# A change to a kernel

A Trainium2 kernel in raw Bass. Each change is traced through the code before it is run; then its result is given, and at the end why.

## The inputs

From the reference program:

~~~python
D_MODEL = 1024
BATCH = 1
SEQ = 256
DEPTH = 2
CHUNK = 64
N_HEADS = 16
N_KV_HEADS = 4
HEAD_DIM = 64
GROUP = N_HEADS // N_KV_HEADS
ATTN_WIDTH = N_HEADS * HEAD_DIM
KV_WIDTH = N_KV_HEADS * HEAD_DIM
WINDOW = 128
WINDOW_CHUNKS = WINDOW // CHUNK
ROPE_THETA = 10000.0
LRU_WIDTH = D_MODEL
LRU_BLOCKS = 16
LRU_BLOCK_DIM = LRU_WIDTH // LRU_BLOCKS
CONV_WIDTH = 4
LRU_C = 8.0
D_FF = ((8 * D_MODEL // 3 + 255) // 256) * 256
IN_WIDTH = 2 * LRU_WIDTH + ATTN_WIDTH + 2 * KV_WIDTH + 2 * D_MODEL
EPS = 1e-6
NEG_INF = -1e30
kernel_name = "hawk_swa_sink_parallel_hybrid"
_drawn_inputs = setup_inputs
def setup_inputs(seed: int = 0) -> dict:
    key = jax.random.key(seed)
    ks = jax.random.split(key, 24)
    f32 = jnp.float32
    def nrm(k, shape, fan_in):
        return jax.random.normal(k, shape, f32) * (fan_in ** -0.5)
    def gain(k):
        return 1.0 + 0.02 * jax.random.normal(k, (DEPTH, D_MODEL), f32)
    x = jax.random.normal(ks[0], (BATCH, SEQ, D_MODEL), f32)
    start = jax.random.randint(ks[1], (BATCH,), 0, 1024, dtype=jnp.int32) * CHUNK
    positions = start[:, None] + jnp.arange(SEQ, dtype=jnp.int32)[None, :]
    a0 = jax.random.uniform(ks[2], (DEPTH, LRU_WIDTH), f32, 0.9, 0.999)
    u0 = a0 ** (1.0 / LRU_C)
    lru_lambda = jnp.log(u0) - jnp.log1p(-u0)
    return {
        "x": x,
        "positions": positions,
        "pre_mix_g": gain(ks[3]),
        "w_in": nrm(ks[4], (DEPTH, D_MODEL, IN_WIDTH), D_MODEL),
        "conv_w": nrm(ks[5], (DEPTH, CONV_WIDTH, LRU_WIDTH), CONV_WIDTH),
        "conv_b": 0.01 * jax.random.normal(ks[6], (DEPTH, LRU_WIDTH), f32),
        "lru_wa": nrm(ks[7], (DEPTH, LRU_BLOCKS, LRU_BLOCK_DIM, LRU_BLOCK_DIM), LRU_BLOCK_DIM),
        "lru_ba": 0.01 * jax.random.normal(ks[8], (DEPTH, LRU_BLOCKS, LRU_BLOCK_DIM), f32),
        "lru_wx": nrm(ks[9], (DEPTH, LRU_BLOCKS, LRU_BLOCK_DIM, LRU_BLOCK_DIM), LRU_BLOCK_DIM),
        "lru_bx": 0.01 * jax.random.normal(ks[10], (DEPTH, LRU_BLOCKS, LRU_BLOCK_DIM), f32),
        "lru_lambda": lru_lambda,
        "attn_sinks": 0.5 * jax.random.normal(ks[11], (DEPTH, N_HEADS), f32),
        "w_pa": nrm(ks[12], (DEPTH, LRU_WIDTH, D_MODEL), LRU_WIDTH),
        "w_pb": nrm(ks[13], (DEPTH, ATTN_WIDTH, D_MODEL), ATTN_WIDTH),
        "w_o": nrm(ks[14], (DEPTH, D_MODEL, D_MODEL), D_MODEL),
        "post_mix_g": gain(ks[15]),
        "pre_ffn_g": gain(ks[16]),
        "w_ffn_gate": nrm(ks[17], (DEPTH, D_MODEL, D_FF), D_MODEL),
        "w_ffn_up": nrm(ks[18], (DEPTH, D_MODEL, D_FF), D_MODEL),
        "w_ffn_down": nrm(ks[19], (DEPTH, D_FF, D_MODEL), D_FF),
        "post_ffn_g": gain(ks[20]),
    }
def setup_inputs(seed=0):
    import zlib
    import numpy as np
    out = dict(_drawn_inputs(seed))
    spreads = {}
    factors = {'lru_ba': 23.346, 'lru_bx': 8.0, 'attn_sinks': 8.0, 'post_ffn_g': 3.559}
    for name, (base, spread) in spreads.items():
        noise = np.random.default_rng([zlib.crc32(name.encode()), seed]).standard_normal(out[name].shape)
        drawn = base * np.exp(spread * noise) if base else spread * noise
        out[name] = __import__('jax').numpy.asarray(drawn.astype(out[name].dtype))
    for name, factor in factors.items():
        out[name] = (out[name] * factor).astype(out[name].dtype)
    return out
~~~

## The kernel

This version passes the check below. Parts that the changes do not touch are left out, as marked.

~~~python
from contextlib import ExitStack
import numpy as np
import concourse.bass as bass
from concourse import mybir
P = 128
F32 = mybir.dt.float32
F32R = mybir.dt.float32r
I32 = mybir.dt.int32
ALU = mybir.AluOpType
ACT = mybir.ActivationFunctionType
AX = mybir.AxisListType
HEAD_DIM = 64
CHUNK = 64
# ... lines 14 to 19 left out
RAW = 3
RING = 4
PANEL = 2048
class Signal:
    def __init__(self, sem, per_layer, start=0):
        self.sem, self.per_layer, self.start = sem, per_layer, start
    def at(self, layer, n):
        assert 1 <= n <= self.per_layer
        return self.sem, layer * self.per_layer + (self.start + n)
def panel_plan(groups):
    plan = [("kv", 0), ("kv", 1), ("q0", 0), ("q0", 1)]
# ... lines 31 to 44 stand in the diff
    uses = four("xn") + [("u", 0), ("u", 1), ("u", 2), ("gates", 0), ("gates", 1), ("u", 3)]
    uses += [("gates", 2), ("gates", 3)] + [("gates", c) for c in range(4, 8)] + four("gate_a")
    uses += four("gelu") + four("gate_b")
    uses += [("pv", 0), ("pv", 1), ("pa", 0), ("pa", 1), ("pv", 2), ("pv", 3)]
# ... lines 49 to 58 stand in the diff
    _, S, D = x.shape
    DEPTH = w_in.shape[0]
    NT = S // P
    KD = D // P
    GROUPS = w_ffn_gate.shape[2] // 512
    TAIL_COL = 512 * GROUPS
    NH = attn_sinks.shape[1]
    NC = S // CHUNK
    CW = conv_w.shape[1]
    assert (S, D, NT, KD, NH, NC, CW) == (256, 1024, 2, 8, 16, 4, 4)
    assert w_ffn_gate.shape[2] == TAIL_COL + 256
    PLAN = panel_plan(GROUPS)
    NPAN = len(PLAN)
    AT = {name: n for n, name in enumerate(PLAN)}
    COL_U, COL_G, COL_Q, COL_KV, COL_GA, COL_GB = 0, 1024, 2048, 3072, 3584, 4608
    with ExitStack() as ctx:
        def sb(name, shape, dt=F32):
            return ctx.enter_context(nc.sbuf_tensor(name, shape, dt))
        def sem(name):
            return ctx.enter_context(nc.semaphore(name))
        def signal(name, per_layer, start=0):
            return Signal(sem(name), per_layer, start)
        raw = sb("weights_raw", [P, RAW, PANEL])
        w_hi = sb("weights_hi", [P, RING, PANEL], F32R)
        w_lo = sb("weights_lo", [P, RING, PANEL], F32R)
        XA = [sb(f"act_a_{s}", [P, KD, S], F32R) for s in ("hi", "lo")]
# ... lines 85 to 89 left out
        IG = sb("lru_i", [P, KD, S])
        AG = sb("lru_a", [P, KD, S])
        KTOK = sb("k_tok", [P, NT, 4, P])
        VT = sb("v_tok", [P, NT, 256])
        VS = sb("v_shifted", [P, 256])
        QT = sb("q_feat", [P, KD, S])
        KT = sb("k_feat", [P, 4, S])
        GT = sb("temps", [P, 2, 512])
# ... lines 98 to 120 left out
        half_r2 = sb("half_rstd_squared", [P, 2])
        idle = sb("unread", [P, 1])
        mhalf = sb("minus_half", [P, 1])
        sm = sb("softmax_small", [P, 4, 6, 8])
# ... lines 125 to 130 stand in the diff
            return ring[:, slot, :].rearrange("p (k f) -> p k f", k=kc)
        xn_hi, xn_lo = XA
        z_hi, z_lo = XB
        thA = QTOK
        gate_w = QT[:, 0:4, :].rearrange("p a (b d) -> p (a b) d", b=2)
# ... lines 136 to 143 stand in the diff
            return U[:, k:k + 2, CW - 1:]
        q_rows = QT[:, :, :].rearrange("p (c a) s -> p c (a s)", c=NC)
# ... lines 146 to 153 left out
            return (0, CHUNK) if c == 0 else (CHUNK * (c - 1), 2 * CHUNK)
# ... lines 155 to 161 stand in the diff
            BEFORE.append(LAST_OF.get(slot % RING))
            LAST_OF[slot % RING] = n
# ... lines 164 to 174 stand in the diff
        gate_w_loaded = signal("gate_weights_loaded", 64)
# ... lines 176 to 179 left out
        xs_done = signal("normed_tile_done", 4)
# ... lines 181 to 222 left out
        x_done = signal("x_updated", 4)
# ... lines 224 to 226 left out
        f_gate = signal("silu_done", 2 * GROUPS + 2)
        f_up = signal("ffn_product_done", 2 * GROUPS + 2)
# ... lines 229 to 232 left out
        rows_loaded, pos_loaded, sinks_loaded, history_done = (
            sem(n) for n in ("rows_loaded", "pos_loaded", "sinks_loaded", "history_done"))
# ... lines 235 to 242 left out
        ones_done, gain_row, gain_spread = (sem(n) for n in ("ones_done", "gain_row_loaded", "gain_spread"))
# ... lines 244 to 266 stand in the diff
            if DEPTH > 2:
# ... lines 268 to 271 left out
        block = ctx.enter_context(nc.Block())
# ... lines 273 to 280 stand in the diff
                        src = w[l][512 * j:512 * j + 512, TAIL_COL:TAIL_COL + 256]
                        sp.dma_start(dst[:, :, 256 * i:256 * i + 256],
                                     src.rearrange("(k p) f -> p k f", p=P)).then_inc(sig, 16)
                    return
# ... lines 285 to 290 stand in the diff
                    w, c = {"kv": (w_in, COL_KV), "q0": (w_in, COL_Q), "q1": (w_in, COL_Q + 512),
                            "gate_a": (w_in, COL_GA), "gate_b": (w_in, COL_GB), "pa": (w_pa, 0),
                            "pb": (w_pb, 0), "fg": (w_ffn_gate, 0), "fu": (w_ffn_up, 0)}[name]
                    c += 512 * (j // 2)
                    src = w[l][512 * (j % 2):512 * (j % 2) + 512, c:c + 512]
# ... lines 296 to 307 left out
            for i, part in enumerate((conv_w.rearrange("l c (k p) -> (l c k) p", p=P),
# ... lines 309 to 318 left out
                sp.dma_start(vec_rows[row:row + part.shape[0], :], part).then_inc(rows_loaded, 16)
            load(0, 2)
            sp.dma_start(pos_i[:, :], positions.rearrange("a (t p) -> p (a t)", p=P),
                         allow_slow_non_contiguous=True).then_inc(pos_loaded, 16)
# ... lines 323 to 330 stand in the diff
                            sp.wait_ge(*x_done.at(l - 1, 4))
                        for b in range(2):
                            for i, src in enumerate((lru_wa, lru_wx)):
                                sp.dma_start(gate_w[64 * b:64 * b + 64, :, 64 * i:64 * i + 64],
                                             src[l].rearrange("(k b) d e -> b d k e", b=2)[b]
                                             ).then_inc(gate_w_loaded.sem, 16)
# ... lines 337 to 350 stand in the diff
            sp.dma_start(out[0, 0:P, :], xres[:, 0, :]).then_inc(stored, 16)
            sp.wait_ge(half_updated, 1)
            sp.dma_start(out[0, P:S, 0:512], xres[:, 1, 0:512]).then_inc(stored, 16)
            sp.wait_ge(*x_done.at(DEPTH - 1, 4))
            sp.dma_start(out[0, P:S, 512:D], xres[:, 1, 512:D]).then_inc(stored, 16)
            sp.wait_ge(stored, 48)
        @block.gpsimd
        def _(pool):
# ... lines 359 to 368 left out
            def own(ins):
                steps[0] += 1
                ins.then_inc(pool_step, 1)
                pool.wait_ge(pool_step, steps[0])
# ... lines 373 to 429 left out
            def layer(l, first, last):
# ... lines 431 to 437 left out
                for m, n in enumerate(NORM_ORDER[:4] + [6, 7] if last else NORM_ORDER):
# ... lines 439 to 442 left out
                    elif last and n == 7:
                        pool.wait_ge(*ms_done.at(l, m + 1))
                        nc.gpsimd.tensor_scalar(ms_eps[:, 7:8], mean_sq[:, 7:8], mean_sq[:, 0:1], EPS,
                                                ALU.add, ALU.add).then_inc(pool_step, 1)
                        pool.wait_ge(pool_step, l * 10 + step)
                        nc.gpsimd.tensor_tensor(rstd[:, 7:8], ms_eps[:, 7:8], mhalf[:, :],
# ... lines 449 to 454 stand in the diff
            mm = nc.tensor.matmul
            def turn_x(l, first, name, t):
                for h in range(2):
                    dst = claim(l, name, 2 * t + h)
                    if h == 0:
                        pe.wait_ge(*xs_done.at(l, first // 2 + t + 1))
                    for k in range(4):
                        f = (4 * h + k) * P
# ... lines 463 to 474 stand in the diff
                spread = mm(acc[:, 2 + h, :], ones_row, GT[0:1, h, :], start=True, stop=True)
# ... lines 476 to 492 left out
            def layer(l, first, last_layer):
                def split_ready(n):
                    pe.wait_ge(*split_done.at(l, n + 1))
                def f_product(name, j, hi, lo):
                    n = AT[name, j]
                    dst = claim(l, name, j)
                    split_ready(n)
                    wh, wl = t_panel(w_hi, SLOT[n], KD), t_panel(w_lo, SLOT[n], KD)
                    for c in range(2):
                        o = dst[:, c * S:c * S + S]
                        for k in range(KD):
                            h, w = wh[:, k, c * P:c * P + P], wl[:, k, c * P:c * P + P]
                            mm(o, h, hi[:, k, :], start=k == 0, stop=False)
                            mm(o, h, lo[:, k, :], start=False, stop=False)
                            last = mm(o, w, hi[:, k, :], start=False, stop=k == KD - 1)
                    last.then_inc(panel_used.sem, 1)
# ... lines 509 to 520 left out
                def t_product(name, j, dsts, hi, lo):
                    split_ready(AT[name, j])
                    for t in range(NT):
                        last = t_panel_product(name, j, dsts[t], hi, lo, t)
                    last.then_inc(panel_used.sem, 1)
                def t_pair(name, c, hi, lo, between=None):
                    dsts = [claim(l, name, 2 * c + t)[:, :] for t in range(NT)]
                    t_product(name, 2 * c, dsts, hi, lo)
                    if between:
                        between()
                    t_product(name, 2 * c + 1, dsts, hi, lo)
                def tile_pass(t, parts, hi, lo, before_last=None, xa=None, halved=()):
                    for i, (name, j0, dst) in enumerate(parts):
                        if dst is None:
                            dst = claim(l, name, j0 + t)[:, :]
                        for j in (j0, j0 + 1):
# ... lines 537 to 541 left out
                            if t == 0 and name in halved:
                                pe.wait_ge(*head_split.at(l, j - j0 + 1))
                                t_panel_product(name, j, dst, hi, lo, t, range(2))
                                ks = range(2, 4)
# ... lines 546 to 548 left out
                            if t == NT - 1:
# ... lines 550 to 555 stand in the diff
                        for half in halves:
                            cols = slice(512 * half, 512 * half + 512)
# ... lines 558 to 626 left out
                def turn_f(c):
                    for t in range(NT):
# ... lines 629 to 635 stand in the diff
                                                       f_prod_t[:, 2 * (c % 2) + t, k * P:k * P + P], ident[:, :])
                        if nk == 4 or t == 1:
                            last.then_inc(f_turned.sem, 1)
# ... lines 639 to 711 left out
                    tile_pass(t, [("pb", 2, claim(l, "pb", 2 + t)[:, :])], xn_hi, xn_lo)
# ... lines 713 to 717 left out
                for t in range(NT):
                    for j in range(4):
# ... lines 720 to 730 left out
                        if t == NT - 1:
                            last.then_inc(panel_used.sem, 1)
                        elif j == 3:
                            last.then_inc(tile0.sem, 1)
# ... lines 735 to 752 stand in the diff
                        turn_f(GROUPS)
# ... lines 754 to 770 left out
        def _(act):
            step = [0]
            def own(ins):
                step[0] += 1
                ins.then_inc(act_step, 1)
                act.wait_ge(act_step, step[0])
            activate = nc.scalar.activation
            act.dma_start(GT[0:1, :, :].rearrange("o h f -> o (h f)"), pre_mix_g[0:1, :]).then_inc(gain_row, 16)
            def signalled(ins, sem, value):
# ... lines 780 to 787 stand in the diff
                                   accum_out=mean_sq[:, n:n + 1]), sem, value)
# ... lines 789 to 816 left out
            def layer(l, first, last_layer):
                step[0] = 0
                def done(ins, sig, n):
                    ins.then_inc(sig.sem, 1)
                def panels_hi(used):
                    for n in SPLIT_AT[used]:
                        act.wait_ge(*panel_used.at(l, used + 1))
                        split_hi(l, n)
# ... lines 825 to 834 left out
                def two(t, j):
                    return t[:, 2 * j:2 * j + 2, :]
# ... lines 837 to 931 left out
                def silu_tanh(c, t):
                    name, width = ("fg", 512) if c < GROUPS else ("fgu", 256)
                    sig, n = multiplied(name, c % GROUPS if c < GROUPS else 0, t)
                    act.wait_ge(*sig.at(l, n))
                    if c:
                        act.wait_ge(*f_gate.at(l, 2 * c + t - 1))
                    if c == 0:
                        act.wait_ge(*rstd_done.at(l, 2 + 2 * t))
# ... lines 940 to 945 stand in the diff
                            act.wait_ge(*f_turned.at(l, 2 * c + t + 1))
                            k = 4 * (c % 2)
                            done(activate(z_hi[:, k:k + 4, P * t:P * t + P], four(bank("turn_f", 2 * c + t)[:, :]),
                                          ACT.Copy, scale=2.0), f_hi_done, 2 * c + t + 1)
                    else:
                        act.wait_ge(*f_turned.at(l, 2 * c + 1))
                        k = 4 * (c % 2)
                        ps = bank("turn_f", 2 * c)[:, :].rearrange("p (t k s) -> p k t s", t=2, k=2)
                        done(activate(z_hi[:, k:k + 2, :].rearrange("p k (t s) -> p k t s", t=2), ps, ACT.Copy,
                                      scale=2.0), f_hi_done, 2 * c + 1)
                for n, (name, j) in enumerate(PLAN[:AT["down", 2 * GROUPS - 3]]):
# ... lines 957 to 973 left out
                    if (name, j) == ("wo", 3):
                        panels_hi(n - 1)
                        act.wait_ge(*panel_used.at(l, n + 1))
                        norm(3, 4, acc[:, 2:4, :].rearrange("p b f -> p (b f)"))
                        panels_hi(n)
                    if name == "fg" and j < 2:
                        silu_tanh(0, j)
# ... lines 981 to 990 stand in the diff
# ... lines 991 to 1031 left out
                    if (name, j) == ("wo", 3):
# ... lines 1033 to 1041 stand in the diff
                def next_hi(n):
                    act.wait_ge(*panel_used.at(l, LAST_OF[n] + 1))
                    split_hi(l + 1, n)
                if not last_layer:
                    act.wait_ge(*x_done.at(l, 3))
# ... lines 1047 to 1069 left out
        def _(dve):
# ... lines 1071 to 1075 left out
            def own(ins):
                count(ins)
                dve.wait_ge(dve_step, step[0])
            def signalled(ins, sem, value):
                ins.then_inc(sem, 1)
# ... lines 1081 to 1088 stand in the diff
                v.scalar_tensor_tensor(QTOK[:, t, :], xres[:, t, :], rstd[:, column:column + 1], g_pre[:, :],
                                       ALU.mult, ALU.mult).then_inc(xs_done.sem, 1)
            def xa_lo(l, first, name, t, halves=range(2)):
                for h in halves:
                    m = first + 2 * t + h + 1
                    dve.wait_ge(*xa_hi_done.at(l, m))
                    cols = slice(P * t, P * t + P)
# ... lines 1096 to 1140 left out
            def layer(l, first, last_layer):
                step[0] = 0
                def done(ins, sig, n):
                    ins.then_inc(sig.sem, 1)
                def panels_lo(used):
                    for n in SPLIT_AT[used]:
                        split_lo(l, n)
                def two(t, j):
                    return t[:, 2 * j:2 * j + 2, :]
# ... lines 1150 to 1338 left out
                    done(v.scalar_tensor_tensor(pair(GT[:, t, :]), thB(c, t), 1.0, pair(bank("pb", 2 * c + t)[:, :]),
                                                ALU.add, ALU.mult), yb_read, 2 * c + t + 1)
# ... lines 1341 to 1343 left out
                def m_lo_part(c, t):
                    dve.wait_ge(*m_hi_done.at(l, 2 * c + t + 1))
                    ks, cols = slice(4 * c, 4 * c + 4), slice(P * t, P * t + P)
                    done(v.scalar_tensor_tensor(z_lo[:, ks, cols], four(bank("turn_m", 2 * c + t)[:, :]), 0.5,
# ... lines 1348 to 1372 stand in the diff
                        for t in range(NT):
                            dve.wait_ge(*f_hi_done.at(l, 2 * c + t + 1))
                            cols = slice(P * t, P * t + P)
                            done(v.scalar_tensor_tensor(z_lo[:, k:k + 4, cols], four(bank("turn_f", 2 * c + t)[:, :]),
                                                        2.0, bits(z_hi[:, k:k + 4, cols]), ALU.mult, ALU.subtract),
                                 f_done, 2 * c + t + 1)
                        return
                    dve.wait_ge(*f_hi_done.at(l, 2 * c + 1))
                    ps = bank("turn_f", 2 * c)[:, :].rearrange("p (t k s) -> p t k s", t=2, k=2)
                    for t in range(NT):
                        cols = slice(P * t, P * t + P)
                        ins = v.scalar_tensor_tensor(z_lo[:, k:k + 2, cols], ps[:, t, :, :], 2.0,
                                                     bits(z_hi[:, k:k + 2, cols]), ALU.mult, ALU.subtract)
                        if t == 0:
                            own(ins)
                    done(ins, f_done, 2 * c + 1)
                if not first:
                    layer_vectors()
                for n, (name, j) in enumerate(PLAN[:AT["down", 2 * GROUPS - 3]]):
# ... lines 1392 to 1425 left out
                    elif name == "fg" and j % 2:
                        silu(j // 2, 0)
# ... lines 1428 to 1440 stand in the diff
                        decay_rates()
# ... lines 1442 to 1482 left out
# ... lines 1483 to 1492 stand in the diff
                if not last_layer:
# ... lines 1494 to 1512 left out
def kernel(**inputs):
# ... lines 1514 to 1517 left out
    for name in INS:
        a = np.ascontiguousarray(inputs[name])
        arrays[f"in_{name}"] = a
        args.append(nc.dram_tensor(f"in_{name}", a.shape, mybir.dt.from_np(a.dtype), kind="ExternalInput").ap())
    shape = inputs["x"].shape
    args.append(nc.dram_tensor("out_0", shape, F32, kind="ExternalOutput").ap())
# ... lines 1524 to 1526 left out
~~~

## The check

Each version is built for the chip and then run in the instruction-level simulator with its race detector on. The run must end, and the outputs must be finite and agree with the reference within bounds. A version can fail by a data race, a semaphore race, a deadlock, NaN or inf, wrong values, a read of memory that it has not written, or a refusal by the build. The simulator fills memory that was never written with NaN and refuses most reads of bytes that still belong to an earlier tile.

## Change 1, to the kernel above

~~~diff
--- before.py
+++ after.py
@@ -31,14 +31,27 @@
     plan += [("u", j) for j in range(4)] + [("q1", 0), ("q1", 1)]
     for name in ("gate_a", "gelu", "gate_b", "pa", "pb", "wo"):
         plan += [(name, j) for j in range(4)]
-    for c in range(groups):
-        plan += [("fg", 2 * c), ("fg", 2 * c + 1), ("fu", 2 * c), ("fu", 2 * c + 1)]
-        if c:
-            plan += [("down", 2 * c - 2), ("down", 2 * c - 1)]
-    plan.remove(("down", 2 * groups - 3))
-    plan += [("fgu", 0), ("fgu", 1)]
+    plan += [("fg", 0), ("fg", 1), ("fu", 0), ("fu", 1)]
+    plan += [("fg", 2), ("fg", 3), ("s", 0), ("s", 1), ("down", 0), ("s", 2), ("fg", 4), ("s", 3), ("fg", 5)]
+    plan += [("s", 4), ("s", 5), ("down", 1), ("s", 6)]
+    plan += [("fg", 6), ("fg", 7), ("s", 7), ("s", 8), ("down", 2), ("s", 9), ("down", 3), ("fg", 8), ("s", 10)]
+    plan += [("fg", 9), ("s", 11), ("down", 4), ("s", 12), ("down", 5), ("s", 13)]
+    plan += [("fgu", 0), ("fgu", 1), ("down", 6)]
     plan += [("down", j) for j in range(2 * groups - 3, 2 * groups + 1)]
     return plan
+def block_loads(plan):
+    loads = []
+    for name, j in plan:
+        if name != "s":
+            loads.append((name, j))
+        elif j % 7 == 0:
+            u = 4 * (j // 7)
+            loads += [("b", u), ("b", u + 2)]
+        elif j % 7 == 1:
+            loads.append(("b", 4 * (j // 7) + 1))
+        elif j % 7 == 2:
+            loads.append(("b", 4 * (j // 7) + 3))
+    return loads
 def work_bank_uses(groups):
     def four(name):
         return [(name, n) for n in range(4)]
@@ -49,10 +62,14 @@
     uses += [("pa", 2), ("pa", 3), ("pb", 0), ("pb", 1), ("pb", 2), ("turn_m", 0)]
     uses += [("turn_m", 1), ("pb", 3), ("turn_m", 2), ("turn_m", 3)]
     uses += [("h", 0), ("h", 1), ("fg", 0), ("fu", 0), ("h", 2), ("h", 3), ("fg", 1), ("fu", 1)]
-    for c in range(1, groups):
-        uses += [(name, 2 * d + t) for name, d in (("fg", c), ("fu", c), ("turn_f", c - 1)) for t in range(2)]
-    n = 2 * groups
-    return uses + [("fgu", 0), ("fgu", 1), ("turn_f", n - 2), ("turn_f", n - 1), ("turn_f", n)]
+    uses = [(use, k % 4) for k, use in enumerate(uses)]
+    def two(name, n, b):
+        return [((name, n), b), ((name, n + 1), b + 1)]
+    uses += two("fg", 2, 2) + two("turn_f", 0, 0) + [(("sa", 0), 0), (("sb", 0), 1), (("sd", 0), 1)] + two("fg", 4, 2)
+    uses += two("fg", 6, 2) + two("turn_f", 2, 0) + [(("sa", 1), 0), (("sb", 1), 1)] + two("turn_f", 4, 2)
+    uses += [(("sd", 1), 1)] + two("fg", 8, 2)
+    uses += two("fgu", 0, 2) + two("turn_f", 6, 0) + two("turn_f", 8, 0) + [(("turn_f", 10), 2)]
+    return uses
 def trunk(nc, x, positions, pre_mix_g, w_in, conv_w, conv_b, lru_wa, lru_ba, lru_wx, lru_bx,
           lru_lambda, attn_sinks, w_pa, w_pb, w_o, post_mix_g, pre_ffn_g, w_ffn_gate, w_ffn_up,
           w_ffn_down, post_ffn_g, out):
@@ -125,6 +142,7 @@
         with nc.sbuf_tensor("q_tok", [P, NT, D], F32) as QTOK, nc.sbuf_tensor("lru_u", [P, KD, S + CW - 1], F32) as U:
             pass
         xs_both = sb("x_sums", [P, 2, 4, 4, P], F32R)
+        xs_hi, xs_lo = xs_both[:, 0, :, :, :], xs_both[:, 1, :, :, :]
         def bits(ap):
             return ap.bitcast(F32)
         def t_panel(ring, slot, kc):
@@ -136,8 +154,16 @@
         junk = KTOK[:, :, :, :].rearrange("p t g d -> p (t g d)")
         h_lru = U[:, :, CW - 1:]
         merged = IG[:, :, :].rearrange("p (t k) s -> p t (k s)", t=NT)
-        f_th_t = IG[:, 0:4, :].rearrange("p (t k) s -> p t (k s)", t=NT)
-        f_silu_t = IG[:, 4:8, :].rearrange("p (t k) s -> p t (k s)", t=NT)
+        f_th_t = KT[:, :, :].rearrange("p (t k) s -> p t (k s)", t=NT)
+        f_silu_t = IG[:, :, :].rearrange("p (b k) s -> p b (k s)", b=4)
+        x_whole = AG[:, :, :]
+        s_first, s_third = (KTOK[:, i, :, :] for i in range(2))
+        s_second, s_fourth = (GT[:, i, :].rearrange("p (k s) -> p k s", k=4) for i in range(2))
+        p1_t, p5_t, u2_t = VT[:, :, :].rearrange("p t f -> p (t f)"), GT[:, 0, :], GT[:, 1, :]
+        def raw_slot(s):
+            if s < RAW:
+                return raw[:, s, :]
+            return (QT, AG)[s - RAW][:, :, :].rearrange("p k s -> p (k s)")
         f_prod_t = UC[:, :, :].rearrange("p (b k) s -> p b (k s)", b=4)
         def thB(c, t):
             k = 4 * t + 2 * c
@@ -155,7 +181,7 @@
         work = [ctx.enter_context(nc.psum_tensor(f"work_{b}", [P, 512], F32)) for b in range(4)]
         acc = ctx.enter_context(nc.psum_tensor("acc", [P, 4, 512], F32))
         SLOT, BEFORE, LAST_OF, slot = [], [], {}, 0
-        skips = [AT["fg", 2 * c] for c in range(2, 2 + -NPAN % RING)]
+        skips = [AT["pa", 0], AT["pb", 0], AT["fgu", 0]][:-NPAN % RING]
         for n in range(NPAN):
             slot += n in skips
             SLOT.append(slot % RING)
@@ -164,11 +190,38 @@
             slot += 1
         assert slot % RING == 0
         SPLIT_AT = {n: [m for m in range(RING, NPAN) if max(m - RING, BEFORE[m]) == n] for n in range(NPAN)}
-        LOADED, total = [], [0] * RAW
-        for n, (name, _) in enumerate(PLAN):
-            total[n % RAW] += 32 if name == "fgu" else 16
-            LOADED.append(total[n % RAW])
-        raw_loaded = [signal(f"raw_loaded_{s}", total[s]) for s in range(RAW)]
+        LOADS = block_loads(PLAN)
+        def read_last(load):
+            name, j = load
+            if name != "b":
+                return AT[load]
+            u = 7 * (j // 4)
+            return (AT["s", u + 6], AT["s", u + 3] + 1, AT["s", u + 5], AT["s", u + 4] + 1)[j % 4]
+        SLOTS = RAW + 2
+        RAW_OF, LOADED_AT, PRIOR, total, holder = {}, {}, [], [0] * SLOTS, [None] * SLOTS
+        for i, load in enumerate(LOADS):
+            free = [s for s in range(SLOTS) if holder[s] is None and
+                    (s < RAW or i >= LOADS.index(("b", 0)) + (0, 2)[s - RAW])]
+            if free:
+                s = free[0]
+            else:
+                s = min((s for s in range(SLOTS) if holder[s] is not None), key=lambda s: holder[s])
+            PRIOR.append((s, holder[s]))
+            holder[s] = read_last(load)
+            total[s] += 32 if load[0] == "fgu" else 16
+            RAW_OF[load], LOADED_AT[load] = s, total[s]
+        assert [RAW_OF[LOADS[i]] for i in range(4)] == [0, 1, 2, 0]
+        SOURCE = [(("b", 4 * (j // 7) + (0, 1, 0, 0, 3, 2, 0)[j % 7]) if name == "s" else (name, j)) for name, j in PLAN]
+        RAWS = [RAW_OF[load] for load in SOURCE]
+        LOADED = [LOADED_AT[load] for load in SOURCE]
+        SUMS = {("s", 7 * u + i): 4 * u + m for u in range(2) for i, m in ((2, 1), (3, 2), (6, 3), (5, 4))}
+        raw_loaded = [signal(f"raw_loaded_{s}", total[s]) for s in range(SLOTS)]
+        summed = signal("block_sum_done", 8)
+        xs_summed = signal("x_sum_done", 4)
+        xs_hi_done = signal("x_sum_hi_done", 4)
+        xs_split = signal("x_sum_split_done", 4)
+        s_copied = signal("unit_part_copied", 6)
+        s_added = signal("unit_part_added", 6)
         hi_done = signal("panel_hi_done", NPAN)
         split_done = signal("panel_split_done", NPAN)
         panel_used = signal("panel_used", NPAN)
@@ -244,23 +297,40 @@
         dve_step, act_step, pool_step, stored = (
             sem(n) for n in ("dve_step", "act_step", "pool_step", "stored"))
         USES = work_bank_uses(GROUPS)
-        USE = {name: n for n, name in enumerate(USES)}
+        BANK = dict(USES)
+        USED_BEFORE, holds = {}, {}
+        for use, b in USES:
+            USED_BEFORE[use] = holds.get(b)
+            holds[b] = use
+        PRODUCTS = [(0, 0), (0, 1)] + [p for c in (1, 3) for p in ((c, 0), (c + 1, 0), (c + 1, 1), (c, 1))]
+        PRODUCTS += [(GROUPS, 0), (GROUPS, 1)]
+        PRODUCT = {p: n + 1 for n, p in enumerate(PRODUCTS)}
         FREED_BY = {"xn": (xa_done, 0), "u": (u_done, 0), "gates": (gates_done, 0),
                     "gelu": (g_read, 0), "gate_a": (gate_th, 0), "gate_b": (gate_th, 4),
                     "pv": (o_done, 0), "pa": (ya_read, 0), "pb": (yb_read, 0), "turn_m": (m_lo_done, 0),
                     "h": (xa_done, 4), "fg": (f_gate, 0), "fu": (f_up, 0), "fgu": (f_up, 2 * GROUPS),
                     "turn_f": (f_done, 0)}
+        def freed_by(use):
+            name, n = use
+            if name == "sa":
+                return f_up, PRODUCT[2 * n + 1, 1]
+            if name in ("sb", "sd"):
+                return s_added, 3 * n + (1 if name == "sb" else 2)
+            sig, first = FREED_BY[name]
+            return sig, first + n + 1
         def bank(name, n):
             if name == "turn":
                 return acc[:, 2 + n % 2, :]
-            return work[USE[name, n] % 4]
+            return work[BANK[name, n]]
         def multiplied(name, c, t):
             first = {("kv", 0): 1, ("q0", 0): 2, ("pb", 1): 3, ("fg", 0): 5, ("fu", 0): 6}.get((name, c))
             if t == 0 and first:
                 return tile0, first
             return panel_used, AT[name, 2 * c + 1] + 1
+        UP_AT = {1: (1, 0), 4: (2, 0), 5: (2, 1), 6: (1, 1)}
         SCORES_AT = [("gelu", 0), ("gelu", 2), ("gate_b", 0), ("gate_b", 2)]
         SOFTMAX_AT = [("gelu", 1), ("gelu", 3), ("gate_b", 1), ("gate_b", 3)]
+        TURNED_AT = {("fg", 2): 0, ("fg", 6): 1, ("s", 8): 2, ("fgu", 0): 3, ("fgu", 1): 4}
         NORM_ORDER = [2, 3, 4, 5, 6, 0, 7, 1]
         def for_layers(eng, layer):
             layer(0, True, DEPTH == 1)
@@ -273,8 +343,8 @@
         @block.sync
         def _(sp):
             def load(l, n):
-                name, j = PLAN[n]
-                sig, slot = raw_loaded[n % RAW].sem, raw[:, n % RAW, :]
+                name, j = LOADS[n]
+                sig, slot = raw_loaded[RAW_OF[name, j]].sem, raw_slot(RAW_OF[name, j])
                 if name == "fgu":
                     dst = slot.rearrange("p (k f) -> p k f", k=4)
                     for i, w in enumerate((w_ffn_gate, w_ffn_up)):
@@ -285,6 +355,9 @@
                 if name in ("u", "gelu"):
                     c = {"u": COL_U, "gelu": COL_G}[name] + 256 * j
                     src = w_in[l][:, c:c + 256]
+                elif name == "b":
+                    c = 512 * (2 * (j // 4) + 1 + (j % 4) // 2)
+                    src = w_ffn_up[l][512 * (j % 2):512 * (j % 2) + 512, c:c + 512]
                 elif name in ("wo", "down"):
                     src = (w_o if name == "wo" else w_ffn_down)[l][256 * j:256 * j + 256, :]
                 else:
@@ -323,8 +396,14 @@
             sp.dma_start(sink_rows[:, :, :], attn_sinks.rearrange("l h -> (l h)").partition_broadcast(P)
                          .rearrange("p (l h) -> p l h", l=DEPTH)).then_inc(sinks_loaded, 16)
             def layer(l, first, last):
-                for n in range(RAW, NPAN):
-                    sp.wait_ge(*split_done.at(l, n - RAW + 1))
+                for n in range(RAW, len(LOADS)):
+                    slot, last_read = PRIOR[n]
+                    if last_read is not None:
+                        sp.wait_ge(*split_done.at(l, last_read + 1))
+                    elif slot == RAW:
+                        sp.wait_ge(*x_done.at(l, 2))
+                    else:
+                        sp.wait_ge(*xs_summed.at(l, 4))
                     load(l, n)
                     if n == RAW:
                         if not first:
@@ -337,14 +416,15 @@
                     if n == 4 + RING + RAW:
                         sp.dma_start(g_pre[:, :], pre_ffn_g[l].partition_broadcast(P)).then_inc(pre_loaded.sem, 16)
                         sp.dma_start(g_post[:, :], post_mix_g[l].partition_broadcast(P)).then_inc(post_loaded.sem, 16)
-                    if n == AT["fg", 2] + RING + RAW:
+                    if LOADS[n] == ("fg", 3):
+                        sp.wait_ge(*xs_done.at(l, 4))
                         sp.dma_start(g_post[:, :], post_ffn_g[l].partition_broadcast(P)).then_inc(post_loaded.sem, 16)
                         if not last:
                             sp.dma_start(g_pre[:, :], pre_mix_g[l + 1].partition_broadcast(P)
                                          ).then_inc(pre_loaded.sem, 16)
                 if not last:
                     for n in range(RAW):
-                        sp.wait_ge(*split_done.at(l, 1 + max(m for m in range(NPAN) if m % RAW == n)))
+                        sp.wait_ge(*split_done.at(l, 1 + holder[n]))
                         load(l + 1, n)
             for_layers(sp, layer)
             sp.wait_ge(*x_done.at(DEPTH - 1, 3))
@@ -449,6 +529,10 @@
                                                 ALU.pow).then_inc(rstd_done.sem, 1)
                     else:
                         rstd_of(n, ms_done.at(l, m + 1), l * 10 + step)
+                if not last:
+                    pool.wait_ge(*x_done.at(l, 4))
+                    nc.gpsimd.memset(U[:, :, 0:CW - 1], 0.0).then_inc(history_done, 1)
+                    pool.wait_ge(history_done, l + 2)
             for_layers(pool, layer)
         @block.tensor
         def _(pe):
@@ -463,12 +547,10 @@
                         last = nc.tensor.transpose(dst[:, k * P:k * P + P], QTOK[:, t, f:f + P], ident[:, :])
                     last.then_inc(turned.sem, 1)
             def claim(l, name, n):
-                k = USE[name, n]
-                if k >= 4:
-                    before, m = USES[k - 4]
-                    freed, first = FREED_BY[before]
-                    pe.wait_ge(*freed.at(l, first + m + 1))
-                return work[k % 4]
+                if USED_BEFORE[name, n]:
+                    freed, m = freed_by(USED_BEFORE[name, n])
+                    pe.wait_ge(*freed.at(l, m))
+                return bank(name, n)
             pe.wait_ge(ones_done, 1)
             pe.wait_ge(gain_row, 16)
             for h in range(2):
@@ -550,6 +632,42 @@
                                 last.then_inc(panel_used.sem, 1)
                         if t == 0:
                             last.then_inc(tile0.sem, 1)
+                def s_product(u, i):
+                    n = AT["s", 7 * u + i]
+                    wh, wl = t_panel(w_hi, SLOT[n], 4), t_panel(w_lo, SLOT[n], 4)
+                    if i == 0:
+                        dst = claim(l, "sa", u)
+                    elif i == 1:
+                        dst = claim(l, "sb", u)
+                    elif i == 2:
+                        dst = claim(l, "sd", u)
+                    elif i == 3:
+                        dst = bank("sa", u)
+                        pe.wait_ge(*s_copied.at(l, 3 * u + 1))
+                    elif i == 4:
+                        dst = bank("sd", u)
+                        pe.wait_ge(*s_copied.at(l, 3 * u + 2))
+                    elif i == 5:
+                        dst = bank("sa", u)
+                        pe.wait_ge(*s_copied.at(l, 3 * u + 3))
+                    else:
+                        dst = bank("sa", u)
+                        pe.wait_ge(*s_added.at(l, 3 * u + 3))
+                    if i == 2:
+                        pe.wait_ge(*xs_split.at(l, 4))
+                    split_ready(n)
+                    for k in range(4):
+                        if i in (0, 1, 6):
+                            ks, cols = k + (0 if i == 0 else 4), slice(P if i == 6 else 0, 2 * P if i == 6 else P)
+                            xh, xl = xn_hi[:, ks, cols], xn_lo[:, ks, cols]
+                        else:
+                            which = {2: 0, 3: 2, 4: 3, 5: 1}[i]
+                            xh, xl = xs_hi[:, which, k, :], xs_lo[:, which, k, :]
+                        adds = i >= 3
+                        mm(dst[:, :], xh, wh[:, k, :], start=k == 0 and not adds, stop=False, skip_group_check=adds)
+                        mm(dst[:, :], xh, wl[:, k, :], start=False, stop=False, skip_group_check=adds)
+                        last = mm(dst[:, :], xl, wh[:, k, :], start=False, stop=k == 3, skip_group_check=adds)
+                    last.then_inc(panel_used.sem, 1)
                 def row_panel(n, k0, hi, lo, t, first, final, halves=range(2)):
                     wh, wl = t_panel(w_hi, SLOT[n], 2), t_panel(w_lo, SLOT[n], 2)
                     for kk in range(2):
@@ -629,7 +747,7 @@
                         nk = 4 if c < GROUPS else 2
                         if nk == 4 or t == 0:
                             dst = claim(l, "turn_f", 2 * c + t)
-                        pe.wait_ge(*f_up.at(l, 2 * c + t + 1))
+                        pe.wait_ge(*f_up.at(l, PRODUCT[c, t]))
                         for k in range(nk):
                             col = (k + (t * nk if nk == 2 else 0)) * P
                             last = nc.tensor.transpose(dst[:, col:col + P],
@@ -735,18 +853,28 @@
                 for t in range(NT):
                     tile_pass(t, [("fg", 0, None), ("fu", 0, None)], xn_hi, xn_lo,
                               (lambda: turn_x(l, 4, "h", 1)) if t == 0 else None, xa=4)
-                for c in range(1, GROUPS):
-                    t_pair("fg", c, xn_hi, xn_lo)
-                    t_pair("fu", c, xn_hi, xn_lo, between=lambda: turn_f(c - 1))
-                    if c == 1:
-                        pe.wait_ge(*x_done.at(l, 2))
-                    for j in (2 * c - 2, 2 * c - 1):
-                        if j == 2 * GROUPS - 3:
-                            continue
+                for n in range(AT["fg", 2], AT["down", 2 * GROUPS - 3]):
+                    name, j = PLAN[n]
+                    if name in ("fg", "fgu"):
+                        if j % 2 == 0:
+                            gate_banks = [claim(l, name, j + t)[:, :] for t in range(NT)]
+                        elif name == "fg" and (j // 2) % 2 == 1:
+                            turn_f(j // 4)
+                        elif name == "fgu":
+                            turn_f(GROUPS - 2)
+                        t_product(name, j, gate_banks, xn_hi, xn_lo)
+                        if (name, j) == ("fgu", 1):
+                            turn_f(GROUPS - 1)
+                    elif name == "s":
+                        s_product(j // 7, j % 7)
+                        if j == 8:
+                            turn_f(2)
+                    else:
+                        if j == 0:
+                            pe.wait_ge(*x_done.at(l, 2))
                         for t in range(NT):
                             last = down_panel(j, t, j == 0, False)
                         last.then_inc(panel_used.sem, 1)
-                t_pair("fgu", 0, xn_hi, xn_lo, between=lambda: turn_f(GROUPS - 1))
                 end = 2 * GROUPS
                 for j in range(end - 3, end + 1):
                     if j == end - 1:
@@ -780,8 +908,11 @@
                 ins.then_inc(sem, 1)
                 act.wait_ge(sem, value)
             def split_hi(l, n):
-                act.wait_ge(*raw_loaded[n % RAW].at(l, LOADED[n]))
-                activate(w_hi[:, SLOT[n], :], raw[:, n % RAW, :], ACT.Copy).then_inc(hi_done.sem, 1)
+                if PLAN[n] in SUMS:
+                    act.wait_ge(*summed.at(l, SUMS[PLAN[n]]))
+                else:
+                    act.wait_ge(*raw_loaded[RAWS[n]].at(l, LOADED[n]))
+                activate(w_hi[:, SLOT[n], :], raw_slot(RAWS[n]), ACT.Copy).then_inc(hi_done.sem, 1)
             def mean_square(n, src, sem, value):
                 scale = (2 if n in (3, 5) else 1) * D ** -0.5
                 signalled(activate(junk[:, :], src, ACT.Square, scale=scale,
@@ -940,6 +1071,19 @@
                     ps = bank(name, 2 * c + t if c < GROUPS else t)[:, 0:width]
                     done(activate(f_th_t[:, t, 0:width], ps, ACT.Tanh, scale=rstd[:, 3 + 2 * t:4 + 2 * t]),
                          f_th, 2 * c + t + 1)
+                def x_sums_hi():
+                    for i in range(4):
+                        act.wait_ge(*xs_summed.at(l, i + 1))
+                        done(activate(xs_hi[:, i, :, :], (s_first, s_third, s_second, s_fourth)[i], ACT.Copy),
+                             xs_hi_done, i + 1)
+                def unit_copy(u, i):
+                    name, step_, dst = {0: ("sa", 1, p1_t), 2: ("sd", 2, p5_t), 3: ("sa", 3, u2_t)}[i]
+                    act.wait_ge(*panel_used.at(l, AT["s", 7 * u + i] + 1))
+                    if u:
+                        act.wait_ge(*f_up.at(l, PRODUCT[2 * u, 1] if i == 2 else PRODUCT[2 * u - (i == 0), 0]))
+                    elif i == 2:
+                        act.wait_ge(*xs_split.at(l, 4))
+                    done(activate(dst, bank(name, u)[:, :], ACT.Copy), s_copied, 3 * u + step_)
                 def f_hi_part(c):
                     if c < GROUPS:
                         for t in range(NT):
@@ -981,10 +1125,17 @@
                     elif name == "fg" and j % 2:
                         silu_tanh(j // 2, 0)
                         silu_tanh(j // 2, 1)
-                    if name == "fu" and j % 2 == 0 and j or (name, j) == ("fgu", 0):
-                        f_hi_part(j // 2 - 1 if name == "fu" else GROUPS - 1)
-                    if (name != "wo" or j < 2) and (name, j) != ("fgu", 1):
+                    if (name, j) == ("fgu", 1):
+                        silu_tanh(GROUPS, 0)
+                        silu_tanh(GROUPS, 1)
+                    if name == "s" and j % 7 in (0, 2, 3):
+                        unit_copy(j // 7, j % 7)
+                    if name != "wo" or j < 2:
                         panels_hi(n)
+                    if (name, j) == ("fg", 1):
+                        x_sums_hi()
+                    if (name, j) in TURNED_AT:
+                        f_hi_part(TURNED_AT[name, j])
                     if first and (name, j) == ("q0", 1):
                         sines()
                     if name == "gelu" and j or (name, j) == ("gate_b", 0):
@@ -1033,9 +1184,6 @@
                         act.wait_ge(*x_done.at(l, 2))
                         norm(4, 5, xres[:, 1, :])
                         xa_hi(l, 4, "h", 1)
-                silu_tanh(GROUPS, 0)
-                silu_tanh(GROUPS, 1)
-                panels_hi(AT["fgu", 1])
                 f_hi_part(GROUPS)
                 act.wait_ge(*tile0.at(l, 7))
                 norm(5, 6, acc[:, 0:2, :].rearrange("p b f -> p (b f)"))
@@ -1081,8 +1229,16 @@
                 dve.wait_ge(sem, value)
             def split_lo(l, n):
                 dve.wait_ge(*hi_done.at(l, n + 1))
-                v.tensor_tensor(w_lo[:, SLOT[n], :], raw[:, n % RAW, :], bits(w_hi[:, SLOT[n], :]),
+                v.tensor_tensor(w_lo[:, SLOT[n], :], raw_slot(RAWS[n]), bits(w_hi[:, SLOT[n], :]),
                                 ALU.subtract).then_inc(split_done.sem, 1)
+                name, j = PLAN[n]
+                if name == "s" and j % 7 in (0, 2, 3, 4):
+                    block_sum(l, j // 7, j % 7)
+            def block_sum(l, u, i):
+                to, what = {0: (0, 2), 2: (0, 3), 3: (0, 1), 4: (2, 3)}[i]
+                dve.wait_ge(*raw_loaded[RAW_OF["b", 4 * u + what]].at(l, LOADED_AT["b", 4 * u + what]))
+                into = raw_slot(RAW_OF["b", 4 * u + to])
+                v.tensor_tensor(into, into, raw_slot(RAW_OF["b", 4 * u + what]), ALU.add).then_inc(summed.sem, 1)
             def normed(l, column, ready, t, gains):
                 dve.wait_ge(*ready)
                 dve.wait_ge(*pre_loaded.at(l, 16 * gains))
@@ -1348,25 +1504,64 @@
                                                 bits(z_hi[:, ks, cols]), ALU.mult, ALU.subtract),
                          m_lo_done, 2 * c + t + 1)
                 def silu(c, t):
-                    if c:
-                        dve.wait_ge(*f_up.at(l, 2 * c + t - 1))
+                    if c > 1:
+                        dve.wait_ge(*f_up.at(l, PRODUCT[c - 2, t]))
                     dve.wait_ge(*f_th.at(l, 2 * c + t + 1))
                     ps = bank("fg", 2 * c + t)[:, :] if c < GROUPS else bank("fgu", t)[:, 0:256]
                     w = 512 if c < GROUPS else 256
-                    done(v.scalar_tensor_tensor(f_silu_t[:, t, 0:w], f_th_t[:, t, 0:w], 1.0, ps, ALU.add, ALU.mult),
-                         f_gate, 2 * c + t + 1)
+                    done(v.scalar_tensor_tensor(f_silu_t[:, 2 * (c % 2) + t, 0:w], f_th_t[:, t, 0:w], 1.0, ps,
+                                                ALU.add, ALU.mult), f_gate, 2 * c + t + 1)
                 def f_product(c, t):
-                    if c < GROUPS:
+                    if c == 0:
                         sig, n = multiplied("fu", c, t)
                         dve.wait_ge(*sig.at(l, n))
                         ps, w = bank("fu", 2 * c + t)[:, :], 512
+                    elif c < GROUPS:
+                        u = (c - 1) // 2
+                        if (c % 2, t) == (1, 1):
+                            dve.wait_ge(*panel_used.at(l, AT["s", 7 * u + 6] + 1))
+                            ps, w = bank("sa", u)[:, :], 512
+                        else:
+                            ps, w = unit_add(u, c % 2, t), 512
                     else:
                         ps, w = bank("fgu", t)[:, 256:512], 256
                     dve.wait_ge(*f_gate.at(l, 2 * c + t + 1))
                     if c == 0:
                         dve.wait_ge(*rstd_done.at(l, 2 + 2 * t))
-                    done(v.scalar_tensor_tensor(f_prod_t[:, 2 * (c % 2) + t, 0:w], f_silu_t[:, t, 0:w],
-                                                half_r2[:, t:t + 1], ps, ALU.mult, ALU.mult), f_up, 2 * c + t + 1)
+                    done(v.scalar_tensor_tensor(f_prod_t[:, 2 * (c % 2) + t, 0:w],
+                                                f_silu_t[:, 2 * (c % 2) + t, 0:w],
+                                                half_r2[:, t:t + 1], ps, ALU.mult, ALU.mult), f_up, PRODUCT[c, t])
+                def unit_add(u, odd, t):
+                    if odd:
+                        dve.wait_ge(*panel_used.at(l, AT["s", 7 * u + 1] + 1))
+                        dve.wait_ge(*s_copied.at(l, 3 * u + 1))
+                        done(v.tensor_tensor(p1_t, bank("sb", u)[:, :], p1_t, ALU.add), s_added, 3 * u + 1)
+                        dve.wait_ge(*s_added.at(l, 3 * u + 1))
+                        return p1_t
+                    name, part, i, m = ("sd", u2_t, 4, 2) if t == 0 else ("sa", p5_t, 5, 3)
+                    dve.wait_ge(*panel_used.at(l, AT["s", 7 * u + i] + 1))
+                    dve.wait_ge(*s_copied.at(l, 3 * u + 3))
+                    done(v.scalar_tensor_tensor(part, bank(name, u)[:, :], -1.0, part, ALU.mult, ALU.subtract),
+                         s_added, 3 * u + m)
+                    dve.wait_ge(*s_added.at(l, 3 * u + m))
+                    return part
+                def x_sums():
+                    def block(k, t):
+                        return x_whole[:, 4 * k:4 * k + 4, P * t:P * t + P]
+                    own(v.tensor_tensor(x_whole, bits(xn_hi[:, :, :]), bits(xn_lo[:, :, :]), ALU.add))
+                    done(v.tensor_tensor(s_first, block(1, 1), block(0, 1), ALU.subtract), xs_summed, 1)
+                    done(v.tensor_tensor(s_third, block(0, 0), block(0, 1), ALU.subtract), xs_summed, 2)
+                    dve.wait_ge(*xs_summed.at(l, 1))
+                    done(v.scalar_tensor_tensor(s_second, s_first, -1.0, block(0, 0), ALU.mult, ALU.subtract),
+                         xs_summed, 3)
+                    dve.wait_ge(*xs_summed.at(l, 3))
+                    done(v.scalar_tensor_tensor(s_fourth, block(1, 0), -1.0, s_second, ALU.mult, ALU.subtract),
+                         xs_summed, 4)
+                def x_sums_lo():
+                    for i in range(4):
+                        dve.wait_ge(*xs_hi_done.at(l, i + 1))
+                        done(v.tensor_tensor(xs_lo[:, i, :, :], (s_first, s_third, s_second, s_fourth)[i],
+                                             bits(xs_hi[:, i, :, :]), ALU.subtract), xs_split, i + 1)
                 def f_lo_part(c):
                     k = 4 * (c % 2)
                     if c < GROUPS:
@@ -1428,13 +1623,21 @@
                         silu(j // 2, 1)
                     if (name, j) == ("fu", 1):
                         f_product(0, 1)
-                    elif name == "fu" and j % 2:
-                        f_product(j // 2, 0)
-                        f_product(j // 2, 1)
-                    if name == "fu" and j % 2 == 0 and j or (name, j) == ("fgu", 0):
-                        f_lo_part(j // 2 - 1 if name == "fu" else GROUPS - 1)
-                    if (name != "wo" or j < 2) and (name, j) != ("fgu", 1):
+                    if name == "s" and j % 7 in UP_AT:
+                        c, t = UP_AT[j % 7]
+                        f_product(2 * (j // 7) + c, t)
+                    if (name, j) == ("fgu", 1):
+                        for t in range(NT):
+                            silu(GROUPS, t)
+                            f_product(GROUPS, t)
+                    if name != "wo" or j < 2:
                         panels_lo(n)
+                    if (name, j) == ("fg", 0):
+                        x_sums()
+                    if (name, j) == ("fu", 0):
+                        x_sums_lo()
+                    if (name, j) in TURNED_AT:
+                        f_lo_part(TURNED_AT[name, j])
                     if not first and (name, j) == ("kv", 0):
                         rope("q0", 0)
                     if first and (name, j) == ("kv", 1):
@@ -1483,10 +1686,6 @@
                     if (name, j) == ("wo", 3):
                         panels_lo(n)
                         xa_lo(l, 4, "h", 1)
-                for t in range(NT):
-                    silu(GROUPS, t)
-                    f_product(GROUPS, t)
-                panels_lo(AT["fgu", 1])
                 f_lo_part(GROUPS)
                 gained(5, 3, 0, 2)
                 add_branch(5, 6, 3, 0)
~~~

### Trace

1. Hunks in order.
- `panel_plan`: 14 `s` panels replace the `fu` panels of groups 1 to 4. `block_loads` lists the DMA loads.
- `work_bank_uses`: explicit banks.
- Aliases: `xs_hi`/`xs_lo`, `f_th_t` on KT, `f_silu_t` on all of IG, `x_whole` on AG, sums on KTOK and GT, parts on VT and GT, raw slots 3 and 4 on QT and AG.
- Skips, slot allocator, new signals. `claim` by predecessor, `PRODUCT` order for `f_up`.
- SP waits and gain loads; a Pool memset of the U history.
- PE `s_product` and schedule; ACT copies and high parts; DVE sums, products and low parts.

2. Plan size. D_FF is 2816, so GROUPS is 5. `fg 0` is panel 34, `fg 2` 38, `s 0` 40, `s 6` 50, `s 7` 53, `s 13` 65, `fgu 0` 66, `down 7` 69; NPAN is 73. -73 % 4 = 3 skips, so 76 slots and the assertion holds. Panels 69 to 72 use ring slots 0 to 3. SPLIT_AT[65] = [68, 69] and SPLIT_AT[68] = [72], all inside the loop that ends at panel 68.

3. Does the seven-product algebra hold? Write a(t,k) for activations and W(k,c) for weights. Sums are first = a11-a10, third = a00-a10, second = a10-a11-a00, fourth = a00+a11-a10-a01. Weight sums are W00+W01, then +W11, then +W10, and W01+W11.
- C00: `sb` plus the copy of `sa` is a00W00+a01W10.
- C01: -(`sd`)-u2. The a10 and a11 terms cancel, leaving a00W01+a01W11.
- C11: -(`sa`)-p5 gives a10W01+a11W11.
- C10: `sa` after `s 6` gives a10W00+a11W10.
`UP_AT` pairs these with (1,0), (2,0), (2,1), (1,1). The values are right.

4. PSUM accumulation. Parts 0, 1 and 2 start their banks; parts 3 to 6 use `start=False` over all 512 columns. By the Trainium skill's PSUM page, ScalarE reads leave the written bits alone, so the later parts add. `sd` shares bank 1 with `sb` and claims it on `s_added` 3u+1, after the read. Part 3 waits for `s_copied` 1, part 4 for 2, part 5 for 3, part 6 for `s_added` 3. No engine reads a bank while PE writes it.

5. Other banks. The first 44 uses are a multiple of four, so `fg 1` ends in bank 2 and `fu 1` in bank 3. `fg 2` waits for `f_gate` 2, `fg 3` for `f_up` 2. `turn_f 2` in bank 0 waits for `f_up` PRODUCT[1,1] = 6, `turn_f 3` for `s_added` 2. `turn_f 4` follows `fg 6`; `fg 8` follows `turn_f 4`; `turn_f 10` follows `fgu 0` with `f_up` 11. PRODUCTS has 12 entries, the per-layer limit.

6. Raw slots. `b0` is load 40 in slot 3 (QT), `b2` load 41 in slot 1 after panel 37, `b1` load 42 in slot 4 (AG) after `xs_summed` 4, `down 0` load 43 in slot 2, `b3` load 44 in slot 0. Is `b1` overwritten before its sum? Its sum follows split 45; holder 46 makes SP wait for split 46, a later VectorE instruction on its FIFO. `b3` has holder 48, one past split 47. `fg 6` then takes slot 4. In the second unit `b4` is slot 1 held to 65, `b6` slot 2 to 63, `b5` slot 3 to 60, `b7` slot 0 to 62; `fgu 0` takes slot 0 after 62. Final holders of slots 0 to 2 are 71, 70, 68. This closes.

7. In-place sums. `block_sum` comes after `split_lo`, which waited for `hi_done`, so ACT's read of the old value is through. Split of `s 2` waits for `summed` 1, `s 3` for 2, `s 6` for 3, `s 5` for 4; the increments come after `s 0`, `s 2`, `s 3`, `s 4`. `s 5` is split at iteration 44, its sum made at 43. No cycle.

8. Is there a deadlock in issue order? SP waits for `xs_done` 4 after issuing load 39; producing it needs only the `wo` stage. ACT waits for `xs_summed` at `fg 1`; DVE makes it at `fg 0`. `turn_f(0)` sits in `fg 3` before its product, and ACT asks for it at iteration 38. `turn_f(3)` needs `f_up` 10, made at `s 13`; `turn_f(4)` needs `f_done` 8, made at `fgu 0`. Every chain moves backward in plan order.

9. Reused scratch. p5 overwrites `s_second` in GT only after `xs_split` 4. In unit 1, p1 waits for PRODUCT[1,0], p5 for [2,1], u2 for [2,0]. `f_silu_t` waits for PRODUCT[c-2,t]. `f_prod_t` for c=3 is written after `s 8`, later on PE than `turn_f(1)`; c=5 follows `fgu 1`, later than `turn_f(3)`. `z_hi` for c=2 is written after `turn_f(2)`, behind `down 1`. KTOK is first rewritten as `junk` at norm 5, behind `tile0` 7. Inside `x_sums` the VectorE page of the Trainium skill warns of stale same-engine reads; `own` and the waits for `xs_summed` 1 and 3 cover each.

10. `xs_lo` lies over U: q_tok takes 8192 bytes and `x_sums` takes 16384, so the U history is overwritten. The Pool memset restores it after `x_done` 4, past all PE reads of the sums. Does the next layer's reader of U wait for it? Pool waits for `history_done` l+2 itself. The printed `rstd_done` increments for the next pre-mix norm come before this memset in Pool order, so they do not carry it. The convolution and its waits are in left-out lines, including which engine reads the history. This is a real exposure, but not settled by the printed code.

11. Space: the large additions are aliases of existing tensors, so no growth. GpSimd touches only SBUF, and x sums are copied to F32R by ACT and subtracted by DVE in legal memories.

12. Weighing: algebra, banks, raw slots, ring slots and signal order close. The riskiest new access is the Pool memset of `U[:, :, 0:CW - 1]` against the next layer's convolution. Its earlier side closes by `x_done` 4; its later side rests on left-out lines, and a data race there would be the first failure. The forecast leans to a pass with that reservation.

Verdict before the run: it passes the check (chance of passing: 63 in 100).

### Result

The version passed the check. It also gave the right result on a Trainium2 chip.

## Why change 1 passed

A near version deadlocked:

~~~text
DeadlockException: Deadlock detected!
simulate(): machine quiescent with 18 timeline(s) still parked — deadlock:
  core 0 I-182: parked on SemWait { wait: SyncWait { sync_type: semaphore, id: 112, ant_name: Some("panel_split_done"), wait_mode: sem_ge_imm, wait_value: Some(58), wait_reg: None }, receive_overhead_ns: 0 }
  core 0 I-2348: parked on SemWait { wait: SyncWait { sync_type: semaphore, id: 167, ant_name: Some("silu_done"), wait_mode: sem_ge_imm, wait_value: Some(7), wait_reg: None }, receive_overhead_ns: 12 }
[cut]
~~~

From that version to this one:

~~~diff
--- before.py
+++ after.py
@@ -860,5 +860,5 @@
                             gate_banks = [claim(l, name, j + t)[:, :] for t in range(NT)]
                         elif name == "fg" and (j // 2) % 2 == 1:
-                            turn_f(j // 2 - 1)
+                            turn_f(j // 4)
                         elif name == "fgu":
                             turn_f(GROUPS - 2)
~~~

The easiest place to break is the transpose inside `fg 7`. There `turn_f(j // 4)` gives `turn_f(1)`. Its `claim` takes ("turn_f", 2) in bank 0, held before by ("sa", 0), so PE waits for `f_up` at PRODUCT[1, 1] = 6, and for ("turn_f", 3) in bank 1 it waits for `s_added` 2. Both come from the first unit, panels 40 to 50, before `fg 6` at panel 51.

The near version had `turn_f(j // 2 - 1)`. For j = 3 both expressions give 0. For j = 7 the old one gives 2, so `claim` takes ("turn_f", 4) in bank 2, held by ("fg", 6), and waits for `silu_done` 7. That increment is `silu(3, 0)`, which follows the tanh that waits for `panel_used` of `fg 7`. PE would issue that increment only in the `t_product` after the wait, so it waits for itself. The message shows exactly `silu_done` parked at 7.

The other parked wait, `panel_split_done` 58, fits SP: load ("fg", 8) takes slot 4 from `down 3`, panel 57. It is likely a consequence. The rule comes from the code: a bank's claim may wait only for work that needs nothing PE issues after the claim.

The trace in hindsight. The pass was right, but no step tested the deciding `turn_f(1)` in `fg 7`. Step 5 gives its bank waits correctly, `f_up` 6 and `s_added` 2; step 8 checks `turn_f(0)`, `turn_f(3)` and `turn_f(4)` only. Step 8 is false in "Every chain moves backward in plan order". ACT's iteration 38 waits for `f_turned` from PE's block of panel 39, 51 for 52, and 66 for 67. Those forward waits close because PE reaches each of these `turn_f` calls, and passes its claims and `f_up` waits, without needing anything that ACT or VectorE does after the wait. The recounted panels, raw slots, seven products and bank claims agree with the code. Step 10 rests on left-out lines for the U history; the result met no fault there, and settles that doubt only for these runs.

To carry over. When PE work is reordered and banks are assigned by hand, evaluate each index expression at every trip that reaches it, and check that the predecessor's release needs no `panel_used` increment that PE issues after the `claim`.
